# A change to a kernel

A Trainium2 kernel in raw Bass. Each change is traced through the code before it is run; then its result is given, and at the end why.

## The inputs

From the reference program:

~~~python
D_MODEL = 1024
BATCH = 1
SEQ = 1024
DEPTH = 1
D_MIX = D_MODEL
D_A = D_MIX // 2
D_B = D_MIX - D_A
CHUNK = 128
H_A = 4
HD_A = D_A // H_A
H_B = 4
HD_B = D_B // H_B
CONV_W = 31
D_FF = 4 * D_MODEL
IN_COLS = 2 * D_A + 2 * D_B
EPS = 1e-6
DEPTH_2 = 2
N_A_LAYERS = DEPTH_2 // 2
N_B_LAYERS = DEPTH_2 - N_A_LAYERS
QB = 128
DA_HEAD_DIM = 64
DA_HEADS = D_MODEL // (2 * DA_HEAD_DIM)
DA_QK = DA_HEADS * 2 * DA_HEAD_DIM
DA_V = DA_HEADS * 2 * DA_HEAD_DIM
DA_IN = 2 * DA_QK + DA_V + DA_V
LAMBDA_INIT = tuple(0.8 - 0.6 * math.exp(-0.3 * l) for l in range(N_A_LAYERS))
SB_HEAD_DIM = 64
SB_HEADS = D_MODEL // SB_HEAD_DIM
SB_W = SB_HEADS * SB_HEAD_DIM
SB_IN = SB_W + SB_W
ROPE_THETA = 500000.0
ROT_DIM = DA_HEAD_DIM // 4
RMS_EPS = 1e-6
_drawn_inputs = setup_inputs
def setup_inputs(seed=0):
    out = dict(first_inputs(seed))
    for name, value in second_inputs(seed + 1).items():
        if name != "x":
            out[name + "_2"] = value
    return out
def setup_inputs(seed=0):
    import zlib
    import numpy as np
    out = dict(_drawn_inputs(seed))
    spreads = {}
    factors = {'sgu_ln_g': 3.856,
     'sgu_ln_b': 8.0,
     'conv_ln_b': 4.939,
     'a_norm_2': 4.021,
     'a_q_norm_2': 8.0,
     'a_k_norm_2': 8.0,
     'a_lq1_2': 7.542,
     'a_lk1_2': 5.4,
     'a_lk2_2': 4.772,
     'a_subln_2': 6.245,
     'kv_norm_2': 7.005,
     'b_norm_2': 7.102}
    for name, (base, spread) in spreads.items():
        noise = np.random.default_rng([zlib.crc32(name.encode()), seed]).standard_normal(out[name].shape)
        drawn = base * np.exp(spread * noise) if base else spread * noise
        out[name] = __import__('jax').numpy.asarray(drawn.astype(out[name].dtype))
    for name, factor in factors.items():
        out[name] = (out[name] * factor).astype(out[name].dtype)
    return out
~~~

## The kernel

This version passes the check below. Parts that the changes do not touch are left out, as marked.

~~~python
import math
from contextlib import ExitStack
import concourse.bass as bass
from concourse import mybir
F32 = mybir.dt.float32
F16 = mybir.dt.float16
BF16 = mybir.dt.bfloat16
I32 = mybir.dt.int32
ALU = mybir.AluOpType
ACT = mybir.ActivationFunctionType
AX = mybir.AxisListType
P = 128
S = 1024
D = 1024
NT = S // P
# ... lines 16 to 31 left out
    def up(self, *key, by=1):
        self.n += by
        self.value[key] = self.n
        return self.sem, by
    def at(self, *key):
        return self.sem, self.value.get(key, 1)
# ... lines 38 to 40 left out
    def then_inc(self, sem, by):
        return self
# ... lines 43 to 45 left out
    def wait_ge(self, sem, value):
        if sem and self.passed.get(sem.name, 0) < value:
            self.passed[sem.name] = value
            if self.engine:
                self.engine.wait_ge(sem, value)
    def matmul(self, *a, **k):
        return self.engine.matmul(*a, **k) if self.engine else Nothing()
    def transpose(self, *a):
        return self.engine.transpose(*a) if self.engine else Nothing()
    def dma_start(self, *a):
        return self.engine.dma_start(*a) if self.engine else Nothing()
    def activation(self, *a, **k):
        return self.engine.activation(*a, **k) if self.engine else Nothing()
# ... lines 59 to 76 left out
    def tensor_reduce(self, *a, **k):
        return self.engine.tensor_reduce(*a, **k) if self.engine else Nothing()
# ... lines 79 to 86 left out
class Banks:
    def __init__(self, ps):
        self.aps = [ps[:, 512 * i:512 * i + 512] for i in range(8)]
        self.turn, self.place, self.held, self.before, self.emptied = 0, {}, {}, {}, {}
# ... lines 91 to 93 left out
    def take(self, key):
        i = self.among[self.turn % len(self.among)]
        self.turn += 1
        return self.take_at(key, i)
    def take_at(self, key, i):
        self.place[key], self.before[key] = i, self.held.get(i)
        self.held[i] = key
        return self.aps[i]
# ... lines 102 to 104 left out
        up = signal.up(*mark)
        for key in keys:
# ... lines 107 to 138 left out
def block_kernel(nc, A):
    ctx = ExitStack()
    with ctx:
# ... lines 142 to 144 left out
        def sig(name):
            if name not in signals:
                signals[name] = Signal(ctx.enter_context(nc.semaphore("s_" + name)))
            return signals[name]
        R0 = sb("R0", [P, 8192])
# ... lines 150 to 152 left out
        RG = sb("RG", [P, 16384])
        WS = RG[:, 8192:16384]
        ident = sb("ident", [P, P])
# ... lines 156 to 172 left out
        lamt = sb("lamt", [P, 8])
        st = sb("st", [P, 64])
        rs = sb("rs", [P, 64])
        dg = sb("dg", [P, 4, P])
# ... lines 177 to 182 left out
        epst = sb("epst", [P, 1])
        PS = ctx.enter_context(nc.psum_tensor("PS", [P, 4096], F32))
        banks = Banks(PS)
# ... lines 186 to 190 left out
        def col(i, n=1):
            return scl[:, i:i + n]
# ... lines 193 to 200 left out
        def w_slot(i):
            s = tile_slot(i)
            return RG[:, 4096 * s + 4096:4096 * s + 8192].bitcast(F16)
        def w_wide(i):
            return TILES[i][1] is None
        def w_half(i, s):
            return w_slot(i)[:, 4096 * s:4096 * s + 4096].rearrange("p (k n) -> p k n", k=4 if w_wide(i) else 8)
        def w_raw(i):
            return RG[:, 12288:16384] if i == 1 else RG[:, 0:4096]
        def w_source(i):
            name, c, rows = TILES[i]
            w = A[name][0] if len(A[name].shape) == 3 else A[name]
            w = w[rows:rows + 512, :] if c is None else w[:, c:c + 512]
# ... lines 214 to 219 left out
        HT = R0[:, :].bitcast(F16).rearrange("p (t s k q) -> p t s k q", t=8, s=2, k=8)
# ... lines 221 to 249 left out
        sgt = [dg[:, :, :].rearrange("p t q -> p (t q)"), OV[:, 1024:1536]]
# ... lines 251 to 254 left out
        gated_abs = R0[:, 6144:8192].bitcast(F16).rearrange("p (j n) -> p j n", j=8)
        gated_sums = mx[:, 16:24]
        MH = [a.bitcast(F16).rearrange("p (s k n) -> p s k n", s=2, k=4) for a in (R3[:, 0:4096], R2[:, 0:4096])]
# ... lines 258 to 262 left out
        FH = [R3[:, 4096 * i:4096 * i + 4096].bitcast(F16).rearrange("p (s k n) -> p s k n", s=2, k=4)
# ... lines 264 to 271 left out
        QT = R2[:, :].bitcast(F16).rearrange("p (t s k q) -> p t s k q", t=8, s=2, k=8)
        KTt = R3[:, 0:8192].bitcast(F16).rearrange("p (s k n) -> p s k n", s=2, k=8)
        VV = view_kt(R1)
        def qkb(u):
            return (R3[:, 4096:6144] if u < 16 else R1[:, 0:2048])[:, 512 * (u % 4):512 * (u % 4) + 512]
        GG = R0[:, :].rearrange("p (t d) -> p t d", t=8)
# ... lines 278 to 283 stand in the diff
        Q2 = R3[:, 0:8192].bitcast(F16).rearrange("p (s k n) -> p s k n", s=2, k=8)
        EB = [WS[:, 1024 * i:1024 * i + 1024] for i in range(4)]
        EC = [WS[:, 4096 + 1024 * i:5120 + 1024 * i] for i in range(3)]
# ... lines 287 to 317 left out
        sb_groups = [(i, [*range(h, h + n, 2), *range(h + 1, h + n, 2)]) for i in range(NT)
                     for n in [(8, 4, 2, 2, 1, 1, 1, 1)[i]] for h in range(0, 16, n)]
        sb_last = {i: max(u for u, (j, _) in enumerate(sb_groups) if j == i) for i in range(NT)}
# ... lines 321 to 326 left out
        def sb_scores(u):
            i, hs = sb_groups[u]
            z = PS[:, 1024 * (u % 3):1024 * (u % 3) + len(hs) * sb_pitch(i)]
            return z.rearrange("p (h k) -> p h k", h=len(hs))[:, :, 0:width(i)]
        def by_head(buffer, u):
            i, hs = sb_groups[u]
# ... lines 333 to 335 left out
        def sb_halves(u):
            i, hs = sb_groups[u]
# ... lines 338 to 344 left out
        def tensor(e):
            full = sig("bank_full")
            def product_t(i, m, n, rhs, key, bank=None, ready=None):
                b = banks.take(key) if bank is None else banks.take_at(key, bank)
                e.wait_ge(*sig("weight").at(i))
                e.wait_ge(*banks.free(key))
                last = 3 if w_wide(i) else 7
                for k in range(last + 1):
                    if ready:
                        e.wait_ge(*ready(k))
                    for ws, hs in ((0, 0), (0, 1), (1, 0)):
                        mm = e.matmul(b, w_half(i, ws)[:, k, 128 * m:128 * m + 128], rhs(k, n, hs),
# ... lines 357 to 364 stand in the diff
                    if ready:
                        e.wait_ge(*ready(k))
                    for hs, ws in ((0, 0), (0, 1), (1, 0)):
                        mm = e.matmul(b, h_lhs(k, t, hs), w_half(i, ws)[:, k, :],
                                      start=(k == 0 and ws + hs == 0), stop=(k == 7 and hs == 1))
                mm.then_inc(*full.up(*key))
                last_product[i] = key
            def bound(i):
                b = banks.take(("bound", i))
# ... lines 374 to 383 left out
            def sums(name, n):
                b = banks.take(("sums", name, n))
# ... lines 386 to 392 left out
            def spread(*key):
                b = banks.take(("spread",) + key)
                e.wait_ge(*sig("diagonal").at(*key))
                e.wait_ge(*banks.free(("spread",) + key))
                e.matmul(b, ones[:, :], dg[:, :, :].rearrange("p t q -> p (t q)"),
                         start=True, stop=True).then_inc(*full.up("spread", *key))
            def tokens(name, n, X, places, ks=range(8)):
                for k in ks:
                    b = banks.take_at((name, n, k), places[k])
                    e.wait_ge(*banks.free((name, n, k)))
                    for t in range(4):
                        mm = e.transpose(b[:, 128 * t:128 * t + 128], X(t)[:, 128 * k:128 * k + 128], ident[:, :])
# ... lines 405 to 408 left out
            def tokens_turned():
                e.wait_ge(*sig("diagonal").at("tokens"))
                for k in range(8):
                    b = banks.take_at(("ht", 0, k), k)
                    e.wait_ge(*banks.free(("ht", 0, k)))
                    for t in range(4):
                        mm = e.matmul(b[:, 128 * t:128 * t + 128], X0[:, t, 128 * k:128 * k + 128], dg[:, t, :],
                                      start=True, stop=True)
                    mm.then_inc(*full.up("ht", 0, k))
            def first_values():
                out = [banks.take_at(("val", m, 0), m) for m in range(2)]
# ... lines 420 to 429 left out
                for m in range(2):
                    for k in range(8):
                        e.wait_ge(*(sig("weight").at(0, k // 2) if k < 6 else sig("weight").at(0)))
# ... lines 433 to 440 left out
            b = banks.take(("cols",))
            e.wait_ge(*sig("rows_in").at("all"))
            e.wait_ge(*banks.free(("cols",)))
            e.transpose(b[:, 0:60], rows_t, ident[0:60, 0:60]).then_inc(*full.up("cols"))
# ... lines 445 to 452 left out
            for m in range(4):
# ... lines 454 to 456 left out
                if m == 0:
                    b = banks.take_at(("taps",), 7)
                    e.wait_ge(*sig("small_in").at("all"))
                    e.wait_ge(*banks.free(("taps",)))
                    e.transpose(b[:, 0:124], taps_t, ident[0:124, 0:124]).then_inc(*full.up("taps"))
                product_t(0, m, 1, h_rhs, ("val", m, 1), places[m][1], ready=h_ready("norm1", 1))
                product_t(1, m, 1, h_rhs, ("gate", m, 1), places[m][2])
            for c in range(3):
                b = banks.take_at(("line", c), (4, 5, 1)[c])
# ... lines 466 to 525 left out
            def centre_spread(mi):
                for n in range(2):
                    key = ("spread", "mix", n, mi)
                    b = banks.take_at(key, banks.place[("cent", 3, 0)]) if (mi, n) == (3, 1) else banks.take(key)
# ... lines 530 to 533 left out
            def out_part(part, n, c, mi, ks=range(4)):
                key = ("out", part, n, c, mi)
                i = 4 + c
                if 0 in ks:
                    b = banks.take(key)
                    e.wait_ge(*sig("weight").at(i))
# ... lines 540 to 587 left out
            def up(c):
                for z, (mi, n) in enumerate(half_first):
                    if c == 0 and z == 1:
                        sums("norm2", 1)
                    if c == 0 and z == 2:
                        spread("norm2", 1)
                    product_t(UP[c], mi, n, h_rhs, ("up", c, mi, n), ready=h_ready("norm2", n))
# ... lines 595 to 612 left out
            def qk_turn(u):
                b = banks.take(("qt", u))
                e.wait_ge(*sig("rotated").at(u))
                e.wait_ge(*banks.free(("qt", u)))
                for h in range(4):
                    mm = e.transpose(b[:, 128 * h:128 * h + 128], qkb(u)[:, 128 * h:128 * h + 128], ident[:, :])
                mm.then_inc(*full.up("qt", u))
            for u, (which, c, t) in enumerate(qk_units):
# ... lines 621 to 627 left out
                product_n(22 + 2 * which + c, t, ("qk", u), ready=h_ready("a_norm_2", t // 4))
                if u > 2:
                    qk_turn(u - 3)
            for c in range(2):
                for t in range(NT):
                    feed(26 + c, t + 1)
# ... lines 634 to 644 stand in the diff
                e.wait_ge(*banks.free(("ot", i, g)))
                for k in range(4):
                    at = 512 * g + 128 * k
                    mm = e.transpose(b[:, 128 * k:128 * k + 128], GG[:, i, at:at + 128], ident[:, :])
# ... lines 649 to 651 left out
            def scores(u):
                i, hs = da_groups[u]
                w = width(i)
                for c in range(2):
                    for q in range(0, da_width(u), 512):
                        banks.take_at(("za", u, c, q), da_bank(u, c) + q // 512)
                        e.wait_ge(*banks.free(("za", u, c, q)))
                for x, h in enumerate(hs):
                    z = [da_scores(u, c)[:, w * x:w * x + w] for c in range(2)]
                    for q in range(0, w, 512):
                        n = min(512, w - q)
                        for a, b in ((0, 0), (0, 1), (1, 0)):
                            for c in range(2):
                                pr = slice(64 * c, 64 * c + 64)
                                e.matmul(z[c][:, q:q + n], QT[pr, i, a, h, :], KTt[pr, b, h, q:q + n],
                                         start=(a + b == 0), stop=(a == 1))
                    mm = [e.matmul(z[c][:, w - 128:w], identb[:, :], maskb[:, :], start=False, stop=True,
                                   skip_group_check=True) for c in range(2)]
                for c in range(2):
                    mm[c].then_inc(*full.up("za", u, c))
            def turn_a(v, part):
                if 0 <= v < N and part < len(halves(da_width(v))):
                    s, at, n = halves(da_width(v))[part]
                    b = banks.take_at(("ta", v, s), 6)
# ... lines 676 to 686 stand in the diff
                    v = u - 3
                    i, hs = da_groups[v]
                    for x, h in enumerate(hs):
                        if h % 4 == 0:
                            banks.take_at(("pva", i, h // 4), 7)
# ... lines 692 to 701 left out
                for x in {N: range(4), N + 1: range(4, 8)}.get(u, ()):
# ... lines 703 to 714 left out
            for c in range(2):
                for z, (mi, n) in enumerate(half_first if c == 0 else tile_first):
# ... lines 717 to 720 left out
                    product_t(32 + c, mi, n, h_rhs, ("k2", c, mi, n), ready=h_ready("kv_norm_2", n))
            for t in range(NT):
                for c in range(2):
                    product_n(34 + c, t, ("v2", c, t))
                if t == 4:
                    spread("b_norm_2", 0)
            for c in range(2):
                for z, (mi, n) in enumerate(half_first if c == 0 else tile_first):
                    if c == 0 and z == 0:
                        spread("b_norm_2", 1)
                    product_t(36 + c, mi, n, h_rhs, ("q2", c, mi, n), ready=h_ready("b_norm_2", n))
            for t in range(NT):
                for c in range(2):
                    product_n(38 + c, t, ("g2", t, c))
            def gate_turn(i):
                for g in range(2):
                    b = banks.take(("gt", i, g))
                    e.wait_ge(*sig("g_gated").at(i, g))
                    e.wait_ge(*banks.free(("gt", i, g)))
                    for k in range(4):
                        at = 512 * g + 128 * k
                        mm = e.transpose(b[:, 128 * k:128 * k + 128], GG[:, i, at:at + 128], ident[:, :])
# ... lines 743 to 745 left out
            def scores(groups):
                items = []
                for u in groups:
                    i, hs = sb_groups[u]
                    for q in range(0, len(hs) * sb_pitch(i), 512):
                        banks.take_at(("zb", u, q), 2 * (u % 3) + q // 512)
                        e.wait_ge(*banks.free(("zb", u, q)))
                    n, z = len(hs), sb_scores(u)
                    order = [x for y in range(n // 2) for x in (y, y + n // 2)] or [0]
                    items += [(u, i, hs[x], z[:, x, :]) for x in order]
                for two in range(0, len(items), 2):
                    pair = items[two:two + 2]
                    w = width(pair[0][1])
                    for q in range(0, w, 512):
                        n = min(512, w - q)
                        for a, b in ((0, 0), (0, 1), (1, 0)):
                            for u, i, h, z in pair:
                                pr = slice(64 * (h % 2), 64 * (h % 2) + 64)
                                e.matmul(z[:, q:q + n], Q2[pr, a, h // 2, 128 * i:128 * i + 128],
                                         K2[pr, b, h // 2, q:q + n], start=(a + b == 0), stop=(a == 1))
                    for u, i, h, z in pair:
                        mm = e.matmul(z[:, w - 128:w], identb[:, :], maskb[:, :], start=False, stop=True,
                                      skip_group_check=True)
                        if two + 2 >= len(items) or len(groups) == 2:
                            if u != groups[0] or len(groups) == 1 or len(pair) == 2:
                                last = mm
                                done.append((u, last))
                for u in groups:
                    [mm for v, mm in done if v == u][-1].then_inc(*full.up("zb", u))
                done.clear()
            done = []
            N = len(sb_groups)
            scores([0])
            for u in range(N + 2):
                if u + 1 < N:
                    if sb_groups[u + 1][0] < 4:
                        scores([u + 1])
                    elif u % 2:
                        scores([u + 1, u + 2])
                for part in range(2):
                    if 1 <= u < N + 1 and part < len(sb_halves(u - 1)):
                        v = u - 1
                        s, at, n = sb_halves(v)[part]
                        b = banks.take_at(("tb", v, s), 6)
# ... lines 790 to 827 left out
        def vector(e):
            full, step = sig("bank_full"), sig("dve_step")
            def measure(i):
                e.wait_ge(*sig("raw1" if i == 1 else "raw").at(i))
                e.tensor_reduce(w_col(i, 0), w_raw(i), AX.X, ALU.max,
                                apply_absolute_value=True).then_inc(*sig("w_peak").up(i))
# ... lines 834 to 852 left out
            def convert(i):
                factor(i)
                convert_low(i)
            def first_peak(j):
                e.wait_ge(*(sig("raw").at(0, 1) if j else sig("raw0").at(0, 0)))
                up = sig("w_peak").up(0) if j else step.up()
                e.tensor_reduce(w_col(0, j), w_raw(0)[:, 2048 * j:2048 * j + 2048], AX.X, ALU.max,
                                apply_absolute_value=True).then_inc(*up)
# ... lines 861 to 876 left out
            def convert_low(i):
                e.wait_ge(*sig("w_high").at(i))
                s = w_slot(i)
                low_half(s[:, 0:4096], s[:, 4096:8192], w_raw(i), w_col(i, 2)).then_inc(*sig("weight").up(i))
# ... lines 881 to 887 left out
            def scale(i, inv, j=0):
                e.wait_ge(*sig("weight").at(i))
# ... lines 890 to 903 left out
            def normalize(name, n, X, raw, ks=range(8)):
                e.wait_ge(*full.at("spread", name, n))
                b = banks.ap(("spread", name, n))
                for k in ks:
# ... lines 908 to 910 left out
                    e.scalar_tensor_tensor(raw(k), X[:, k, cols512(n)], gain(name, k), b, ALU.mult, ALU.mult).then_inc(*up)
# ... lines 912 to 930 left out
            e.memset(epst[:, :], EPS).then_inc(*sig("constants").up("eps"))
# ... lines 932 to 936 left out
            e.tensor_reduce(scl[:, 6:12], cols[:, 0:48].rearrange("p (g k) -> p g k", g=6), AX.X, ALU.max,
                            apply_absolute_value=True)
            e.tensor_reduce(scl[:, 24:26], cols[:, 52:60].rearrange("p (g k) -> p g k", g=2), AX.X, ALU.max,
                            apply_absolute_value=True).then_inc(*sig("gain_peak").up())
# ... lines 941 to 1015 left out
            for j in range(3):
                e.tensor_copy(bias_part, bias).then_inc(*step.up())
                e.wait_ge(*step.last())
                if j == 0:
                    e.tensor_scalar(bias_parts, bias_part, ident[0:3, 0:1], None, ALU.mult).then_inc(*step.up())
# ... lines 1021 to 1067 left out
            e.tensor_tensor_reduce(LB0[:, 256:320], LB0[:, 256:320], LB0[:, 320:384], 1.0, 0.0, ALU.mult, ALU.add,
                                   lamt[:, 1:2]).then_inc(*sig("lambda_sums").up())
            def attention_gains():
                e.wait_ge(*sig("lambda_exp").at())
                e.tensor_scalar(lamt[:, 4:5], lamt[:, 3:4], -LAM0, None, ALU.add).then_inc(*step.up())
                e.wait_ge(*step.last())
                e.tensor_tensor(lamt[:, 5:6], lamt[:, 4:5], lamt[:, 2:3], ALU.subtract).then_inc(*step.up())
                for g, j in ((qg, 0), (kg, 1)):
                    e.tensor_reduce(col(116 + j), g, AX.X, ALU.max, apply_absolute_value=True).then_inc(*step.up())
# ... lines 1077 to 1122 left out
            e.tensor_copy(identb[:, :], ident[:, :]).then_inc(*sig("constants").up("identity"))
            run_taps(1)
            e.wait_ge(*sig("gated_sum").at(3, 1))
            e.tensor_reduce(col(86), gated_sums, AX.X, ALU.max).then_inc(*sig("gated_peak").up())
# ... lines 1127 to 1161 left out
            def out_scale(part, c):
                if part:
                    e.wait_ge(*sig("weight").at(4 + c))
# ... lines 1165 to 1224 left out
            def up(c):
                for z in range(8):
                    if c == 0 and z == 1:
                        inverse("norm2", 1)
                        diagonal(("norm2", 0), ("norm2", 1), 4)
                    if c == 0 and z in (2, 3):
                        normalize("norm2", 1, XT, lambda k: SQ2n[:, k, :], range(4 * z - 8, 4 * z - 4))
                    feed(UP[c], z + 1)
                    if z == 0:
                        h_scale(UP[c], "norm2")
                    for y in range(z + 1) if c == 0 and z == 3 else [z] if c or z > 3 else []:
                        ff_square(c, y)
                e.wait_ge(*sig("ff_square").last())
                e.tensor_reduce(col(112 + c % 2), col(96 + 8 * (c % 2), 8), AX.X,
                                ALU.max).then_inc(*sig("ff_peak").up(c))
# ... lines 1240 to 1300 left out
            def qk_norm(u):
# ... lines 1302 to 1309 left out
                e.tensor_reduce(oss[:, 0:8], g3(sqb), AX.X, ALU.add).then_inc(*sig("qk_sum").up(u))
# ... lines 1311 to 1354 left out
            def gate_peak(t):
                e.wait_ge(*sig("gg_gain").at(t))
                e.tensor_reduce(col(32 + t), GG[:, t, :], AX.X, ALU.max, apply_absolute_value=True).then_inc(*step.up())
            for t in range(NT):
                if t == 0:
                    h_scale(28, "a_norm_2")
                    h_scale(29, "a_norm_2")
                    measure(30)
                if t == 2:
# ... lines 1364 to 1370 stand in the diff
                o3 = GG[:, i, :].rearrange("p (h e) -> p h e", h=8)
                e.wait_ge(*sig("o_rs").at(i // 4))
                e.tensor_tensor(o3, o3, r3, ALU.mult).then_inc(*sig("o_gated_dve").up(i))
# ... lines 1374 to 1393 left out
            def top(u, sides):
# ... lines 1395 to 1406 left out
                e.tensor_reduce(out, z, AX.X, ALU.max, negate=True).then_inc(*sig("top_a").up(u, sides[-1]))
            N = len(da_groups)
            for u in range(N + 4):
                if u < da_first:
                    top(u, (0, 1))
                elif u < N:
                    top(u, (0,))
                    top(u, (1,))
                if 1 <= u < N + 1:
# ... lines 1416 to 1422 stand in the diff
                    e.wait_ge(*step.last())
                    e.scalar_tensor_tensor(ro, l_sum(0, i, hs[0], n), lamt[:, 5:6], ri, ALU.mult,
                                           ALU.mult).then_inc(*step.up())
                    e.wait_ge(*step.last())
                    for x in range(n):
                        ax = a[:, w * x:w * x + w]
                        join = e.scalar_tensor_tensor(ax, a2[:, w * x:w * x + w], ro[:, x:x + 1], ax, ALU.mult, ALU.add)
                    join.then_inc(*sig("joined_a").up(v))
                if 3 <= u < N + 3 and da_groups[u - 3][1][-1] % 4 == 3:
                    i, hs = da_groups[u - 3]
                    g = hs[-1] // 4
                    gg = GG[:, i, cols512(g)]
# ... lines 1435 to 1437 left out
                    e.wait_ge(*sig("o_square").at(i, g))
                    e.tensor_tensor(gg, banks.ap(("pva", i, g)), gg, ALU.mult).then_inc(
# ... lines 1440 to 1455 stand in the diff
                    finish_start(0)
                if u == da_first + 8:
# ... lines 1458 to 1460 left out
                for x in {N: range(4), N + 1: range(4, 8)}.get(u, ()):
# ... lines 1462 to 1483 left out
            for c in range(2):
# ... lines 1485 to 1492 left out
                e.wait_ge(*sig("weight").at(32 + c))
# ... lines 1494 to 1505 left out
            for c in range(2):
# ... lines 1507 to 1512 left out
                e.wait_ge(*sig("weight").at(36 + c))
# ... lines 1514 to 1533 left out
            N = len(sb_groups)
            for u in range(N + 3):
                if u >= 3:
                    i, hs = sb_groups[u - 3]
                    if hs[-1] % 8 == 7:
                        g = hs[-1] // 8
                        gg = GG[:, i, cols512(g)]
                        e.wait_ge(*full.at("pvb", i, hs[-1]))
                        e.wait_ge(*sig("bank_act").at("g2", i, 1))
                        e.tensor_tensor(gg, banks.ap(("pvb", i, g)), gg, ALU.mult).then_inc(
                            *banks.empty([("pvb", i, g)], sig("g_gated"), i, g))
                if u < N:
                    i, hs = sb_groups[u]
# ... lines 1547 to 1552 left out
                if u < N:
                    i, hs = sb_groups[u]
# ... lines 1555 to 1558 left out
                    e.tensor_tensor(eb, eb, ec, ALU.mult).then_inc(*sig("joined_b").up(u))
                if u - 1 in sb_pieces:
                    s = w_slot(40)
# ... lines 1562 to 1572 stand in the diff
            for c in range(2):
                for t in range(NT):
                    cc = col(96 + 2 * t + c)
                    e.wait_ge(*sig("weight").at(40 + c))
# ... lines 1577 to 1587 left out
                    if (c, t) == (0, 3):
                        convert(41)
        def scalar(e):
            full = sig("bank_full")
            def convert(i):
                e.wait_ge(*sig("w_factor").at(i))
                j = {40: 39, 41: 37, 31: 28}.get(i, i - 3)
                if j >= 0:
                    e.wait_ge(*full.at(*last_product.get(j, ())))
                if i == 31:
                    e.wait_ge(*full.at("pva", NT - 1, 7))
                    e.wait_ge(*sig("joined_a").at(len(da_groups) - 1))
                if i == 41:
                    e.wait_ge(*full.at("pvb", NT - 1, 15))
                    e.wait_ge(*sig("joined_b").at(len(sb_groups) - 1))
                e.activation(w_slot(i)[:, 0:4096], w_raw(i), ACT.Copy, scale=w_col(i, 2)).then_inc(*sig("w_high").up(i))
            def feed(i, use):
                if (i, use) in CONVERT:
                    convert(CONVERT[i, use])
            def square(name, n, k, X, ready):
                e.wait_ge(*ready)
                for j in range(2 if name == "final" else 1):
# ... lines 1610 to 1612 left out
                    e.activation(squares_at(name, n, k, j), X[:, k, cols512(n)], ACT.Square, scale=scale_).then_inc(
                        *sig("square").up(name, n, k, j))
            def root(name, n):
                e.wait_ge(*full.at("sums", name, n))
                e.wait_ge(*sig("constants").at("eps"))
                e.activation(st[:, 4 * n:4 * n + 4], banks.ap(("sums", name, n))[:, 0:4], ACT.Sqrt, bias=epst[:, 0:1],
                             scale=1.0 / D).then_inc(*banks.empty([("sums", name, n)], sig("root"), name, n))
            def normalize(name, n, raw, ks=range(8), ready=None):
                if ready:
                    e.wait_ge(*ready)
# ... lines 1623 to 1629 left out
            def total(i):
                e.wait_ge(*sig("raw1" if i == 1 else "raw").at(i))
                if i == 2:
                    e.wait_ge(*sig("weight").at(1))
                if 3 <= i < 7:
                    e.wait_ge(*full.at(*last_product.get(i - 3, ())))
                out = R3[:, 0:2048].bitcast(F16) if i == 7 else w_slot(i)[:, 0:4096]
                if i == 7:
                    e.wait_ge(*full.at("out", 0, 1, 1, 3))
                e.activation(out, w_raw(i), ACT.Abs, accum_out=w_col(i, 0)).then_inc(*sig("w_sum").up(i))
            e.dma_start(ident[:, :], A["c_ident"]).then_inc(*sig("ident_in").up(by=16))
            e.wait_ge(*sig("constants").at("eps"))
            e.activation(lamt[:, 6:7], epst[:, 0:1], ACT.Sqrt)
# ... lines 1643 to 1646 left out
            def tokens_root(n):
                for t in range(4 * n, 4 * n + 4):
# ... lines 1649 to 1651 left out
                    e.activation(XS[:, t % 4, :], X0[:, t, :], ACT.Square, accum_out=mx[:, t:t + 1]).then_inc(
# ... lines 1653 to 1655 left out
                e.activation(st[:, 4 * n:4 * n + 4], mx[:, 4 * n:4 * n + 4], ACT.Sqrt, bias=epst[:, 0:1],
# ... lines 1657 to 1702 left out
            e.activation(lamt[:, 2:4], lamt[:, 0:2], ACT.Exp).then_inc(*sig("lambda_exp").up())
# ... lines 1704 to 1717 left out
            e.activation(st[:, 16:24], bna[:, :, 1], ACT.Sqrt, bias=epst[:, 0:1]).then_inc(*sig("v_root").up())
# ... lines 1719 to 1733 left out
            for h in range(4):
                for n in range(2):
                    e.wait_ge(*sig("bank_dve").at("sgu", h, n))
                    e.activation(gated_abs[:, 2 * h + n, :], MIX[:, h, cols512(n)], ACT.Abs,
                                 accum_out=gated_sums[:, 2 * h + n:2 * h + n + 1]).then_inc(*sig("gated_sum").up(h, n))
# ... lines 1739 to 1808 left out
            def up(c):
                for z in range(8):
                    if c == 0 and z == 1:
                        root("norm2", 1)
                    if c == 0 and z in (2, 3):
                        normalize("norm2", 1, lambda k: SQ2n[:, k, :], range(4 * z - 8, 4 * z - 4))
                    feed(UP[c], z + 1)
                    for y in range(z + 1) if c == 0 and z == 3 else [z] if c or z > 3 else []:
                        ff_relu(c, y)
                    if c == 0 and z == 4:
                        total(7)
# ... lines 1820 to 1825 left out
            def final_roots(n):
                c = 4 * n
                e.wait_ge(*full.at("sums", "final", n))
                e.activation(st[:, c:c + 4], banks.ap(("sums", "final", n))[:, 0:4], ACT.Sqrt, bias=epst[:, 0:1],
                             scale=1.0 / D).then_inc(*sig("final_root").up(n))
                e.wait_ge(*sig("bank_dve").at("final", n))
                e.activation(st[:, 8 + c:12 + c], st[:, 16 + c:20 + c], ACT.Sqrt, bias=epst[:, 0:1],
# ... lines 1833 to 1863 left out
            def qk_square(u):
# ... lines 1865 to 1872 left out
                e.activation(orr[:, 0:8], oss[:, 0:8], ACT.Sqrt, bias=epst[:, 0:1], scale=1.0 / 64).then_inc(
# ... lines 1874 to 1898 left out
            for c in range(2):
                for t in range(NT):
# ... lines 1901 to 1903 left out
                    e.wait_ge(*sig("spilled").at())
                    e.wait_ge(*full.at("vv", c, t))
# ... lines 1906 to 1920 stand in the diff
                e.wait_ge(*full.at("ot", i, 1))
                e.activation(HT[:, i, 0, 4 * g:4 * g + 4, :], banks.ap(key).rearrange("p (k q) -> p k q", k=4),
# ... lines 1923 to 1928 left out
            def turned(v, part):
                if 0 <= v < N and part < len(halves(da_width(v))):
                    s, at, n = halves(da_width(v))[part]
                    e.wait_ge(*full.at("ta", v, s))
                    if v >= 2:
                        i, hs = da_groups[v - 2]
                        e.wait_ge(*full.at("pva", i, hs[-1]))
                    e.copy(AT[v % 2][:, at:at + n], banks.ap(("ta", v, s))[:, 0:n]).then_inc(
                        *banks.empty([("ta", v, s)], sig("turned_a"), v, s))
# ... lines 1938 to 1944 stand in the diff
                if c == 1 and u >= 3:
                    e.wait_ge(*sig("joined_a").at(u - 3))
# ... lines 1947 to 1953 left out
                for x, h in enumerate(hs):
                    j = da_scale(u, c, x)
                    ex = e.activation(out[:, w * x:w * x + w], da_scores(u, c)[:, w * x:w * x + w], ACT.Exp,
                                      bias=mx[:, j:j + 1], scale=ssc, accum_out=l_sum(c, i, h))
# ... lines 1958 to 1963 stand in the diff
                if 3 <= u < N + 3 and da_groups[u - 3][1][-1] % 4 == 3:
                    i, hs = da_groups[u - 3]
# ... lines 1966 to 1968 left out
                    if (i, g) != (0, 0):
                        e.wait_ge(*(sig("o_sum").at(i, 0) if g else sig("o_sum").at(i - 1, 1)))
# ... lines 1971 to 1977 stand in the diff
                    finish_high(x // 2, x % 2)
            finish_root(1)
            convert(31)
# ... lines 1981 to 2026 left out
            for t in range(NT):
                for c in range(2):
# ... lines 2029 to 2031 left out
                    e.activation(GG[:, t, cols512(c)], banks.ap(key), ACT.Silu, scale=w_scale(38 + c)).then_inc(
# ... lines 2033 to 2040 left out
            def turned(v, part):
                if 0 <= v < N and part < len(sb_halves(v)):
                    s, at, n = sb_halves(v)[part]
                    e.wait_ge(*full.at("tb", v, s))
                    if v >= 2:
                        i, hs = sb_groups[v - 2]
# ... lines 2047 to 2054 stand in the diff
                    e.wait_ge(*full.at("zb", u))
                    e.wait_ge(*sig("zsc").at(1))
                    if u >= 3:
# ... lines 2058 to 2060 left out
                turned(u - 2, 1)
                if u < N:
                    if u >= 4:
                        e.wait_ge(*full.at("tb", u - 4, 1))
# ... lines 2065 to 2070 stand in the diff
                    e.activation(piece(w_slot(40), u), piece(w_raw(40), u), ACT.Copy, scale=w_col(40, 2)).then_inc(
                        *sig("w_high").up(40, u))
            gate_high(0)
            gate_high(1)
            for c in range(2):
                for t in range(NT):
# ... lines 2077 to 2083 left out
                    if (c, t) == (0, 3):
                        convert(41)
        def gpsimd(e):
# ... lines 2087 to 2122 left out
            def up(c):
                for z in range(8):
                    feed(UP[c], z + 1)
                e.wait_ge(*sig("ff_peak").at(c))
                across(col(121 + c % 2), col(112 + c % 2)).then_inc(*sig("ff_top").up(c))
# ... lines 2128 to 2163 left out
            for t in range(NT):
                gg = GG[:, t, :].rearrange("p (h e) -> p h e", h=8)
                e.wait_ge(*sig("bank_act").at("gg", t, 1))
                e.tensor_tensor(gg, gg, subln.rearrange("p (o e) -> p o e", o=1).broadcast_to([P, 8, P]),
                                ALU.mult).then_inc(*sig("gg_gain").up(t))
            def finish_tile(i):
                r3 = rs[:, 32 + 8 * (i % 4):40 + 8 * (i % 4)].rearrange("p (h o) -> p h o", o=1).broadcast_to([P, 8, P])
                o3 = GG[:, i, :].rearrange("p (h e) -> p h e", h=8)
# ... lines 2172 to 2193 left out
            for i in range(NT):
                e.wait_ge(*sig("g_peak").at(i))
                across(col(32 + i), col(24 + i)).then_inc(*sig("g_top").up(i))
            measure(41)
        def sync(e):
            def load(i):
# ... lines 2200 to 2205 stand in the diff
                if t == 4:
                    for j in range(2):
                        e.dma_start(w_raw(0)[:, 2048 * j:2048 * j + 2048].rearrange("p (k n) -> p k n", k=4),
# ... lines 2209 to 2227 left out
            e.wait_ge(*sig("bank_full").at("za", len(da_groups) - 1, 1))
# ... lines 2229 to 2232 left out
            e.wait_ge(*sig("bank_full").at("zb", len(sb_groups) - 1))
# ... lines 2234 to 2279 left out
    row, col = i[:, None], i[None, :]
# ... lines 2281 to 2308 left out
~~~

## The check

Each version is built for the chip and then run in the instruction-level simulator with its race detector on. The run must end, and the outputs must be finite and agree with the reference within bounds. A version can fail by a data race, a semaphore race, a deadlock, NaN or inf, wrong values, a read of memory that it has not written, or a refusal by the build. The simulator fills memory that was never written with NaN and refuses most reads of bytes that still belong to an earlier tile.

## Change 1, to the kernel above

~~~diff
--- before.py
+++ after.py
@@ -278,6 +278,10 @@
         EA = [WS[:, 1024 * i:1024 * i + 1024] for i in range(4)]
         E2 = [WS[:, 4096 + 1024 * i:5120 + 1024 * i] for i in range(3)]
         AT = [OV[:, 0:1024], WS[:, 7168:8192]]
+        def ea(u):
+            return RG[:, 512 * u:512 * u + 512] if u < 4 else EA[u % 4]
+        def e2(u):
+            return RG[:, 2048 + 512 * u:2560 + 512 * u] if u < 3 else E2[u % 3]
         X3 = view_kt(R3)
         K2 = R1[:, :].bitcast(F16).rearrange("p (s k n) -> p s k n", s=2, k=8)
         V2 = view_kt(R2)
@@ -357,8 +361,8 @@
                                       start=(k == 0 and ws + hs == 0), stop=(k == last and ws == 1))
                 mm.then_inc(*full.up(*key))
                 last_product[i] = key
-            def product_n(i, t, key, ready=None):
-                b = banks.take(key)
+            def product_n(i, t, key, ready=None, bank=None):
+                b = banks.take(key) if bank is None else banks.take_at(key, bank)
                 e.wait_ge(*sig("weight").at(i))
                 e.wait_ge(*banks.free(key))
                 for k in range(8):
@@ -634,11 +638,11 @@
                     product_n(26 + c, t, ("vv", c, t))
                     if c == 0 and t < 3:
                         qk_turn(29 + t)
-            for t in range(NT):
+            for t in range(NT - 1):
                 if t == 2:
                     bound(30)
                 for c in range(2):
-                    product_n(28 + c, t, ("gg", t, c))
+                    product_n(28 + c, t, ("gg", t, c), bank=6 + c if t == NT - 2 else None)
             def finish_turn(i, g, bank=None):
                 b = banks.take(("ot", i, g)) if bank is None else banks.take_at(("ot", i, g), bank)
                 e.wait_ge(*sig("o_gated_pool").at(i) if i < 4 or i == 7 else sig("o_gated_dve").at(i))
@@ -676,11 +680,18 @@
                     e.wait_ge(*sig("joined_a").at(v))
                     e.wait_ge(*banks.free(("ta", v, s)))
                     for x in range(0, n, 128):
-                        mm = e.transpose(b[:, x:x + 128], EA[v % 4][:, at + x:at + x + 128], ident[:, :])
+                        mm = e.transpose(b[:, x:x + 128], ea(v)[:, at + x:at + x + 128], ident[:, :])
                     mm.then_inc(*full.up("ta", v, s))
             N = len(da_groups)
-            for u in range(N + 3):
-                if u < N:
+            scores(0)
+            scores(1)
+            product_n(28, NT - 1, ("gg", NT - 1, 0), bank=6)
+            scores(2)
+            product_n(29, NT - 1, ("gg", NT - 1, 1), bank=7)
+            for u in range(2, N + 3):
+                if u == 2:
+                    scores(3)
+                if 4 <= u < N:
                     scores(u)
                 turn_a(u - 2, 0)
                 if u >= 3:
@@ -1364,7 +1375,7 @@
                     factor(30)
                 if t == 3:
                     convert_low(30)
-                if t < NT - 1:
+                if t < NT - 2:
                     gate_peak(t)
             def finish_tile(i):
                 r3 = rs[:, 32 + 8 * (i % 4):40 + 8 * (i % 4)].rearrange("p (h o) -> p h o", o=1).broadcast_to([P, 8, P])
@@ -1416,7 +1427,7 @@
                     v = u - 1
                     i, hs = da_groups[v]
                     w, n = width(i), len(hs)
-                    a, a2 = EA[v % 4], E2[v % 3]
+                    a, a2 = ea(v), e2(v)
                     ri, ro = oss[:, 8 * (v % 2):8 * (v % 2) + n], oss[:, 8 * (v % 2) + 4:8 * (v % 2) + 4 + n]
                     e.wait_ge(*sig("exp").at(v, 1))
                     e.reciprocal(ri, l_sum(1, i, hs[0], n)).then_inc(*step.up())
@@ -1440,16 +1451,18 @@
                         *banks.empty([("pva", i, g)], sig("o_out"), i, g))
                     e.tensor_reduce(oss2[:, c0:c0 + 4], sqb.rearrange("p (h e) -> p h e", h=4), AX.X,
                                     ALU.add).then_inc(*sig("o_sum").up(i, g))
-                if u == 3:
+                if u == 4:
+                    gate_peak(NT - 2)
+                if u == 5:
                     gate_peak(NT - 1)
                     e.wait_ge(*step.last())
                     e.tensor_reduce(col(123), col(32, 8), AX.X, ALU.max).then_inc(*sig("o_peak").up())
-                if 8 <= u < 12:
-                    j = u - 8
+                if 16 <= u < 20:
+                    j = u - 16
                     e.wait_ge(*sig("raw").at(31))
                     e.tensor_reduce(col(112 + j), w_raw(31)[:, 1024 * j:1024 * j + 1024], AX.X, ALU.max,
                                     apply_absolute_value=True).then_inc(*step.up())
-                if u == 12:
+                if u == 20:
                     e.wait_ge(*step.last())
                     e.tensor_reduce(w_col(31, 0), col(112, 4), AX.X, ALU.max).then_inc(*sig("w_peak").up(31))
                 if u == da_first + 5:
@@ -1562,11 +1575,6 @@
                     e.wait_ge(*sig("w_high").at(40, u - 1))
                     low_half(piece(s, u - 1), piece(s[:, 4096:8192], u - 1), piece(w_raw(40), u - 1), w_col(40, 2)).then_inc(
                         *(sig("weight").up(40) if u - 1 == sb_pieces[-1] else step.up()))
-                if u >= 3 and sb_groups[u - 3][1][-1] == 15:
-                    i = sb_groups[u - 3][0]
-                    e.wait_ge(*sig("g_gated").at(i, 1))
-                    e.tensor_reduce(col(24 + i), GG[:, i, :], AX.X, ALU.max,
-                                    apply_absolute_value=True).then_inc(*sig("g_peak").up(i))
             for i in range(2):
                 gate_factor(i)
                 gate_low(i)
@@ -1906,15 +1914,18 @@
                     e.wait_ge(*sig("w_scale").at(26 + c, 0))
                     e.activation(VV[:, t, cols512(c)], banks.ap(("vv", c, t)), ACT.Copy, scale=w_scale(26 + c)).then_inc(
                         *banks.empty([("vv", c, t)], sig("bank_act"), "vv", c, t))
-            for t in range(NT):
-                if t == 3:
-                    convert(30)
+            def gate_silu(t):
                 for c in range(2):
                     key = ("gg", t, c)
                     e.wait_ge(*full.at("gg", t, 1))
                     e.wait_ge(*sig("w_scale").at(28 + c, 0))
                     e.activation(GG[:, t, cols512(c)], banks.ap(key), ACT.Silu, scale=w_scale(28 + c)).then_inc(
                         *banks.empty([key], sig("bank_act"), *key))
+            for t in range(NT - 1):
+                if t == 3:
+                    convert(30)
+                gate_silu(t)
+            e.activation(lamt[:, 7:8], epst[:, 0:1], ACT.Exp).then_inc(*sig("table").up())
             def finish_high(i, g):
                 key = ("ot", i, g)
                 e.wait_ge(*sig("o_factor").at())
@@ -1938,7 +1949,7 @@
             def exp(u, c):
                 i, hs = da_groups[u]
                 w = width(i)
-                out = EA[u % 4] if c == 0 else E2[u % 3]
+                out = ea(u) if c == 0 else e2(u)
                 e.wait_ge(*sig("top_a").at(u, c) if u >= da_first else sig("top_a").at(u, 1))
                 if c == 0 and u >= 4:
                     e.wait_ge(*full.at("ta", u - 4, halves(da_width(u - 4))[-1][0]))
@@ -1958,6 +1969,8 @@
                 ex.then_inc(*banks.empty(held, sig("exp"), u, c))
             N = len(da_groups)
             for u in range(N + 4):
+                if u == 0:
+                    e.wait_ge(*sig("weight").at(30))
                 if u < N:
                     exp(u, 0)
                 turned(u - 2, 1)
@@ -1971,7 +1984,13 @@
                     e.activation(sqb, bo, ACT.Square).then_inc(*sig("o_square").up(i, g))
                 if u < N:
                     exp(u, 1)
-                turned(u - 1, 0)
+                if u == 2:
+                    gate_silu(NT - 1)
+                    e.wait_ge(*sig("table").at())
+                    e.activation(lamt[:, 7:8], epst[:, 0:1], ACT.Exp)
+                    turned(0, 0)
+                if u >= 2:
+                    turned(u - 1, 0)
                 if u == da_first + 5:
                     finish_root(0)
                 for x in {N: range(4), N + 1: range(4, 8)}.get(u, ()):
@@ -2047,8 +2066,12 @@
                         e.wait_ge(*full.at("pvb", i, hs[-1]))
                     e.copy(AT2[v % 2][:, at:at + n], banks.ap(("tb", v, s))[:, 0:n]).then_inc(
                         *banks.empty([("tb", v, s)], sig("turned_b"), v, s))
+            def gate_sum(i):
+                e.wait_ge(*sig("g_gated").at(i, 1))
+                e.activation(dg[:, :, :].rearrange("p t q -> p (t q)").bitcast(F16), GG[:, i, :], ACT.Abs,
+                             accum_out=col(24 + i)).then_inc(*sig("g_peak").up(i))
             N = len(sb_groups)
-            for u in range(N + 2):
+            for u in range(N + 4):
                 if u < N:
                     i, hs = sb_groups[u]
                     g, held = hs[0] // 8, [("zb", u, q) for q in range(0, len(hs) * sb_pitch(i), 512)]
@@ -2065,6 +2088,8 @@
                     e.activation(by_head(EB[u % 4], u), sb_scores(u), ACT.Sigmoid, scale=zsc[:, g:g + 1]).then_inc(
                         *banks.empty(held, sig("beta"), u))
                 turned(u - 1, 0)
+                if u >= 4 and sb_groups[u - 4][1][-1] == 15:
+                    gate_sum(sb_groups[u - 4][0])
                 if u in sb_pieces:
                     e.wait_ge(*sig("w_factor").at(40))
                     e.wait_ge(*full.at(*last_product.get(39, ())))
@@ -2200,6 +2225,9 @@
                 name = "raw1" if i == 1 else "raw"
                 if i > 1:
                     e.wait_ge(*sig("weight").at(0 if i == 2 else i - 1))
+                if i == 31:
+                    e.wait_ge(*sig("bank_full").at("ta", 3, 0))
+                    e.wait_ge(*sig("joined_a").at(2))
                 e.dma_start(w_raw(i).rearrange("p (k n) -> p k n", k=4 if w_wide(i) else 8),
                             w_source(i)).then_inc(*sig(name).up(i, by=16))
             for t in range(NT):
~~~

### Trace

1. Hunks in order.
   - `ea(u)`, `e2(u)`: units 0-3 and 0-2 move from `EA`/`E2` in `WS` to RG columns 0:2048 and 2048:3584, which is `w_raw` of every tile but 1.
   - `product_n`: optional `bank`.
   - PE gate loop: runs to t=6, with t=6 in banks 6 and 7.
   - PE attention: prologue of `scores(0..2)` with the two t=7 products, then the loop from u=2.
   - Vector: `gate_peak` 6 and 7 move to u=4 and u=5; the raw 31 peak moves to u=16..20; the join uses `ea`/`e2`.
   - Vector, second attention: the `g_peak` maximum is removed.
   - Scalar: `gate_silu`, a `table` semaphore, a write to `lamt[:, 7:8]`, a wait on weight 30, `gate_silu(7)` at u=2, and `turned(0, 0)` moved.
   - Scalar, second attention: `gate_sum` writes `dg` and `col(24+i)`; the loop runs to N+4.
   - Sync: two waits before load 31.

2. Widths of `ea`/`e2`. A slice is 512 floats, so `da_width` must be at most 512 for u<4. `da_groups` and `da_first` are left out. The printed lines bear on it: `ri` and `ro` sit four columns apart, so a group holds at most four heads, and tile 0 at width 128 then gives 512. `top(u, (0, 1))` handles both sides together only below `da_first`, and `finish_root(0)` for tiles 0-3 runs at `da_first + 5`. This fits 512 for the early units, but the sizes rest on unprinted lines.

3. Can `exp(0,0)` overwrite raw 30 while it is read? Scalar waits `weight.at(30)`. `convert_low(30)` increments it after `w_high`, so scalar's high half and vector's low half have both read `w_raw(30)`. Vector does `convert_low(30)` at t=3, which needs no unit of attention. Closed.

4. Can load 31 overwrite `ea`/`e2` too early? It waits for `ta 3,0` and `joined_a(2)`. The last reader of `ea(3)` is PE's transpose for v=3. Those of `ea(0..2)` come earlier on PE, whose matmuls complete in order by the Trainium skill's TensorE page. The last reader of `e2(2)` is the join with v=2. Both are covered if a 512-wide unit has one half; `halves` is left out. Vector first needs raw 31 at u=16, and `joined_a(3)` arises at u=4, so no cycle.

5. Are weights 28 and 29 still live when `WS` is written? Tile 31 follows tile 28 (`31: 28`) and others below 40 follow i-3, so 28 and 29 fill two slots; `tile_slot` is left out, and the two may be all of `WS`. First writes to `WS`: `exp(3,1)` into `E2[0]`, `exp(4,0)` into `EA[0]`, `turned(1)` into `AT[1]`. These follow `za` of unit 3, `za` of unit 4 and `ta` of unit 1, each issued on PE after both t=7 products. Ordered.

6. GG and HT are both R0, and tile t takes 1024 floats in each. Does `gate_silu(7)` overwrite HT tile 7 while PE reads it? It waits `full.at("gg", t, 1)`, the later product. Closed.

7. `scores` waits only for bank frees. Are QT and KTt ready when `scores(0)` runs before gate tile 7? Gate tiles 2-5 make the last eight rotating takes, so if the rotation covers all eight banks, each of 0-5 is held by one of them. Freeing needs a silu, which waits for `w_scale(28)`, made by vector at t=0 after its earlier work; scalar's earlier copies also precede it in its FIFO. Whichever of these evacuates `qt` is ordered.

8. PE and scalar by hand.
   - `gg 7,0` in bank 6 waits for silu of `gg 6,0`; `gg 7,1` in bank 7 for `gg 6,1`. Both precede scalar's attention loop.
   - Scalar u=0,1: exp of units 0 and 1, from scores already issued. Vector joins 0 and 1 in trips 1 and 2.
   - Scalar u=2: `exp(2,0)`, `exp(2,1)`, then `gate_silu(7)`, which needs only PE's prologue. Then `turned(0,0)` needs PE trip 2: `scores(3)` takes unit 0's banks, freed by `exp(0,*)`; `ta 0` takes bank 6, freed by the silu just done. `turned(1,0)` needs PE trip 3, with bank 6 freed by `turned(0,0)`.
   - PE trip 3 then takes bank 7 for `pva`, freed by silu of `gg 7,1`.
   - Trip 4: `scores(4)` needs `exp(1,*)`. Middle and last trips are as before.

   If a 512 unit had two halves, `turned(0,1)` would come before `turned(0,0)` at u=2 and block. A bank holds 512 columns, and the wait on `ta 3,0` as last read matches one half. No cycle in the printed lines.

9. Pool stalls at its t=7 `gg_gain` until scalar u=2. Does vector need Pool sooner? `gate_peak(6)` sits at vector u=4 and `gate_peak(7)` at u=5; vector u=3 needs scalar's `o_square` at u=3, past the silu. Tile 6 and 7 gates are not yet multiplied by `pva` there. `step.last()` at u=5 covers `col(38)` and `col(39)`. Closed.

10. `lamt[:, 7:8]`: the second Exp waits `sig("table").at()`, so the two writes are ordered. `epst` was awaited earlier. `lamt` has eight columns; column 7 appears in no other printed line.

11. `gate_sum`. GG tile i: `g_gated(i, 1)` is incremented on vector after g=0, so all 1024 columns are final. Output: `dg` is 512 floats, hence 1024 fp16, a shape match. The last printed spread, `b_norm_2` 1, precedes the `zb` scores that scalar awaited. Abs has an accumulator precedent in `gated_abs`, and the accumulator is an fp32 column.

12. Do successive `gate_sum` calls overwrite `dg` unordered? Tile 0 ends at unit 1, so its sum is at scalar u=5; tile 1 ends at unit 5, its sum at u=9 after `g_gated(1,1)` from vector trip 8. Vector trip 7 forms `joined_b(7)` from scalar's unit 7 work, issued after u=5; the Trainium skill calls ScalarE's queue strict FIFO. Tile 7 ends at N-1 and is summed at u=N+3, the loop's last trip. Its vector step is trip N+2. No deadlock, and all eight `g_peak` values come.

13. The bound is now a row sum, up to 1024 times the maximum. It only shrinks the scaled fp16 halves. If the target is near 1, values near 0.001 keep an error near 2^-24, relative 6e-5 for the pair. `gate_factor` is left out, but `gated_abs` uses the same bound. fp16 overflow in `dg` would need a gated value above 65504, unlikely for normalized inputs.

14. Riskiest is the early `exp` write into `w_raw`, closed by the `weight.at(30)` wait and, on reload, by `ta 3,0` with `joined_a(2)`. What remains is unprinted group sizes and halves. No fault is found in the printed lines; the forecast is a pass.

Verdict before the run: it passes the check (chance of passing: 82 in 100).

### Result

The version passed the check. It also gave the right result on a Trainium2 chip.

## Why change 1 passed

A near version failed with a data race:

~~~text
RaceCondition: Single-core race (core 0)
WRITE(R0) without proper synchronization with prior op READ(R0) which is PE instruction #5821, but this WRITE is only synchronized with PE instructions through #5819.
Prior Instruction I-13347 :  PE Matmult out=[dt.float32@PS_set+512:[[4096, 128], [1, 512]]] in=[dt.float16@RG_set+28672:[[32768, 128], [1, 512]], dt.float16@R0_set:[[16384, 128], [1, 128]]] start_tensor_calc=False stop_tensor_calc=False tile_size=(128, 128) tile_position=(0, 0) 
[cut]
~~~

From that version to this one:

~~~diff
--- before.py
+++ after.py
@@ -690,5 +690,7 @@
             product_n(29, NT - 1, ("gg", NT - 1, 1), bank=7)
             for u in range(2, N + 3):
-                if 3 <= u < N:
+                if u == 2:
+                    scores(3)
+                if 4 <= u < N:
                     scores(u)
                 turn_a(u - 2, 0)
@@ -1916,5 +1918,5 @@
                 for c in range(2):
                     key = ("gg", t, c)
-                    e.wait_ge(*full.at("gg", t, c))
+                    e.wait_ge(*full.at("gg", t, 1))
                     e.wait_ge(*sig("w_scale").at(28 + c, 0))
                     e.activation(GG[:, t, cols512(c)], banks.ap(key), ACT.Silu, scale=w_scale(28 + c)).then_inc(
~~~

One place to break is R0, which holds both `HT` (`HT = R0[:, :].bitcast(F16)...`) and `GG` (`GG = R0[:, :]...`). Each tile's gate, tile 7's included, is written over the bytes that the same tile's products read as `HT`.

`product_n(28, NT - 1, ...)` and `product_n(29, NT - 1, ...)` both read all of `HT` tile 7. `gate_silu` writes its c=0 half once `full.at("gg", t, 1)` is met. That signal comes from the last matmul of the second product, and the Trainium skill's TensorE page says matmuls complete in program order, so every read is over.

The near version waited on `full.at("gg", t, c)`, so the c=0 write needed only the first product. Its message reports a write to R0 not ordered after a PE read of R0: a matmul with a 512-column moving operand from RG and output at `PS_set+512`, bank 1. Its R0 operand has no offset, so it is the start of `HT` tile 0 (s=0, k=0), not tile 7; the read that the c=0 wait leaves uncovered is in tile 0's second product.

The rule, from code and message: a write into shared bytes must wait for the last reader, not the first. The `scores(3)` hunk changes no wait on R0: `scores` reads `QT` and `KTt`, in R2 and R3.

The trace in hindsight. The forecast was right, and step 6 decided it: it names the R0 overlap and the wait on the later product. Steps 2, 4 and 8 rested on left-out `da_groups`, `da_width` and `halves`; step 5 on `tile_slot`; step 7 on the bank rotation; step 13 on `gate_factor`. The pass settles, for the simulator, the widths, the reuse of raw 30 columns, the slot order, and the row-sum bound for these inputs. The chip run gave the right result too. Step 14 ranked the early `exp` write as riskiest; the near run broke at the R0 write instead.

To carry over. When a result is written over the operand of the products that make it, check that the wait names the last product reading those bytes, not the one whose bank is being emptied.
